# A change to a kernel

A Trainium2 kernel in raw Bass. Each change is traced through the code before it is run; then its result is given, and at the end why.

## The inputs

From the reference program:

~~~python
D_MODEL = 1024
BATCH = 1
SEQ = 256
DEPTH = 1
D_MIX = D_MODEL
N_MIXERS = 4
GROUP_W = D_MIX // N_MIXERS
CONF_KERNEL = 31
CONF_GROUPS = 4
GN_EPS = 1e-5
SCONV_KERNEL = 3
ATT_HEADS = 4
HEAD_DIM = GROUP_W // ATT_HEADS
MOBA_BLOCK = 256
MOBA_TOP_K = 3
Q_BLOCK = 128
LRU_BLOCKS = 4
LRU_BLOCK_W = GROUP_W // LRU_BLOCKS
LRU_CONV = 4
LRU_C = 8.0
D_FF = 4 * D_MODEL
RMS_EPS = 1e-6
CONF_COLS = 2 * GROUP_W
SC_COLS = 3 * GROUP_W
ATT_COLS = 3 * GROUP_W
LRU_COLS = 2 * GROUP_W
IN_COLS = CONF_COLS + SC_COLS + ATT_COLS + LRU_COLS
DEPTH_2 = 2
N_META = 16
N_A_LAYERS = DEPTH_2 // 2
N_B_LAYERS = DEPTH_2 - N_A_LAYERS
POOL_WINDOWS = (2, 4, 8, 16)
POOL_GROUP = D_MODEL // len(POOL_WINDOWS)
SB_HEADS = 16
SB_HEAD_DIM = D_MODEL // SB_HEADS
PEER_HEADS = 8
PEER_N_KEYS = 128
PEER_N_EXPERTS = PEER_N_KEYS * PEER_N_KEYS
PEER_TOPK = 16
PEER_QUERY_DIM = 256
PEER_HALF = PEER_QUERY_DIM // 2
PEER_CHUNK = 16
EPS = 1e-6
_drawn_inputs = setup_inputs
def setup_inputs(seed=0):
    out = dict(first_inputs(seed))
    for name, value in second_inputs(seed + 1).items():
        if name != "x":
            out[name + "_2"] = value
    return out
def setup_inputs(seed=0):
    import zlib
    import numpy as np
    out = dict(_drawn_inputs(seed))
    spreads = {}
    factors = {'conf_dw_b': 2.699,
     'conf_gn_b': 4.446,
     'lru_ba': 8.0,
     'lru_bx': 8.0,
     'norm_mix_2': 6.02,
     'norm_ffn_2': 3.685,
     'kv_norm_2': 6.039,
     'k_norm_2': 8.0,
     'q_norm_2': 8.0}
    for name, (base, spread) in spreads.items():
        noise = np.random.default_rng([zlib.crc32(name.encode()), seed]).standard_normal(out[name].shape)
        drawn = base * np.exp(spread * noise) if base else spread * noise
        out[name] = __import__('jax').numpy.asarray(drawn.astype(out[name].dtype))
    for name, factor in factors.items():
        out[name] = (out[name] * factor).astype(out[name].dtype)
    return out
~~~

## The kernel

This version passes the check below. Parts that the changes do not touch are left out, as marked.

~~~python
import math
from contextlib import ExitStack
import concourse.bass as bass
from concourse import mybir
F32, BF16 = mybir.dt.float32, mybir.dt.bfloat16
I32, U32 = mybir.dt.int32, mybir.dt.uint32
ALU = mybir.AluOpType
ACT = mybir.ActivationFunctionType
X = mybir.AxisListType.X
P = 128
BANK = 512
D = 1024
KD = D // P
T = 256
NT = T // P
META = 16
L = META + T
GW = 256
NC = GW // P
# ... lines 20 to 23 left out
ATT_H, HD = 4, 64
LRU_C = 8.0
EPS, GN_EPS = 1e-6, 1e-5
PH, KEYS, TOPK = 8, 128, 16
EXPERTS = KEYS * KEYS
RING = 8
RING_W = 6
DEEP = 8
NEG = -1.0e30
MASKED = -3.0e38
POOL_GROUPS = 4
V_CONF = 0
V_SC = V_CONF + CONF_K * NC
V_LRUW = V_SC + SC_K * NC
# ... lines 38 to 45 stand in the diff
def program(nc, x, vectors, w_in, lru_wa, lru_wx, w_out, post_mix_g, mlp_w1, mlp_w2, post_mlp_g, meta_tokens, norm_ffn,
            pool_w, pool_scale, w_kv, w_q, w_o, peer_wq, peer_keys, peer_uv, out):
    ctx = ExitStack()
    with ctx:
# ... lines 50 to 52 left out
        def S(name):
            if name not in named:
                named[name] = nc.alloc_semaphore(name=name)
                count[name] = 0
            return named[name]
# ... lines 58 to 63 left out
        def step(engine, instruction, signals):
            instruction.then_inc(S(signals), 1)
            count[signals] += 1
            engine.wait_ge(S(signals), count[signals])
        W = 16912
        big = sb("big", [P, W + 16384])
        h = sb("residual", [P, 3, D])
        hn = sb("normed", [P, NT, D])
        ua = sb("ua", [P, 18 * 256])
        sc = sb("sc", [P, 17 * 256])
        gb = sb("gain_rows", [P, 2, D])
        vec = sb("vectors", [P, VECS])
        ident = sb("ident", [P, P])
# ... lines 77 to 79 left out
        half_col = sb("half", [P, 1])
        stats = sb("stats", [P, 12])
        lam_s = sb("softplus_lam", [P, 6 * NC])
        lam8 = sb("minus_8_softplus", [P, NC])
        att_m = sb("att_m", [P, 2 * ATT_H])
# ... lines 85 to 87 left out
        four_times = sb("four_times", [P, KD, P])
# ... lines 89 to 95 left out
        half_i = sb("half_i", [P, 2, TOPK], U32)
        half_f = sb("half_f", [P, 2, TOPK])
# ... lines 98 to 100 left out
        picked = sb("picked", [P, 2, TOPK])
        expert = sb("expert", [P, DEEP, TOPK], U32)
# ... lines 103 to 110 left out
        def bank(b, n=1):
            return ps[:, BANK * b:BANK * (b + n)]
        def cut(ap, lo, a, b):
            return ap[:, lo:lo + a * b].rearrange("p (a b) -> p a b", a=a)
# ... lines 115 to 135 left out
        w1b = [cut(big, 4096, KD, CHUNK), cut(big, 8192, KD, CHUNK)]
        w2b = [cut(big, 12288, FT, D), cut(big, 0, FT, D)]
        h2t = cut(ua, 0, KD, T)
# ... lines 139 to 145 stand in the diff
        keys_t0 = gb[:, :, :].rearrange("p a (j n) -> p (a j) n", n=KEYS)
# ... lines 147 to 159 stand in the diff
        meta_scale, meta_gain = gb[0:META, 0, :], sc[0:META, 1536:1536 + D]
        meta_rows = sc[0:META, 2560:2560 + D]
# ... lines 162 to 180 left out
        q_in = cut(big, W + 12548, KD, P)
        wt_meta = cut(big, W + 13572, 2, 2 * P)
        qt1 = cut(big, W + 10368, 2 * PH, P)
# ... lines 184 to 195 stand in the diff
            step(act, nc.scalar.activation(scratch[0:rows], h[0:rows, t, :], ACT.Square,
                                           accum_out=stats[0:rows, t:t + 1]), "act_order")
            act_root_mean(act, rows, t, tag)
        def act_root_mean(act, rows, t, tag):
            step(act, nc.scalar.activation(stats[0:rows, 6 + t:7 + t], stats[0:rows, t:t + 1], ACT.Sqrt, scale=1.0 / D,
                                           bias=eps_col[0:rows]), tag + "_std")
        def act_squares_by_halves(act, t, ready, tag, scratch):
            for half in range(2):
                cols = slice(BANK * half, BANK * (half + 1))
                act.wait_ge(S(ready), half + 1)
                step(act, nc.scalar.activation(scratch[:, cols], h[:, t, cols], ACT.Square,
                                               accum_out=stats[:, (t, 5)[half]:(t, 5)[half] + 1]), "act_order")
                if half == 0:
                    step(act, nc.scalar.activation(stats[:, t:t + 1], stats[:, t:t + 1], ACT.Identity, scale=1.0 / D,
# ... lines 210 to 215 stand in the diff
        def zero_products(pe, n):
# ... lines 217 to 235 stand in the diff
        L0_UNITS = 16
        META_UNIT = len(UNITS)
        SPLIT, SLOTS = TOPK * L0_UNITS, TOPK * len(UNITS)
        SLOT_MOVES = 7 * TOPK
# ... lines 240 to 246 left out
            return sum(opens_group(i) for i in range(u + 1)) - 1
        def slots_done(engine, name, n):
# ... lines 249 to 255 stand in the diff
        def loaded(n):
            return S(f"pair{n % RING}_loaded{n // SPLIT}")
        def loads_of(n):
# ... lines 259 to 285 stand in the diff
                pe.wait_ge(S("q_out"), u)
            for p in range(2):
                last = nc.tensor.transpose(bank(6)[:, P * p:P * (p + 1)], q_rows[u % 2][:, P * p:P * (p + 1)], ident[:])
            last.then_inc(S("q_t"), 1)
        def query_columns_act(act, u):
# ... lines 291 to 293 left out
            nc.scalar.activation(q_cols[u % 2], bank(6)[:, 0:256], ACT.Copy).then_inc(S("q_out"), 1)
        def scores0_pe(pe, u):
            half = UNITS[u][3]
            pe.wait_ge(S("q_out"), u + 1)
            if u >= 1:
                pe.wait_ge(S("ffn0_scores_out"), u)
# ... lines 300 to 305 left out
        def scores0_act(act, u):
# ... lines 307 to 309 left out
            nc.scalar.activation(scores[:, u, :], bank(7)[:, 0:256], ACT.Copy).then_inc(S("ffn0_scores_out"), 1)
        FIRST = 2
        def peer_head_pe(pe, other_tile):
            pe.wait_ge(S("peer_wq0_loaded"), 32)
            queries_pe(pe, 0)
# ... lines 315 to 344 stand in the diff
                query_columns_pe(pe, u - 1)
            if u < L0_UNITS:
                queries_pe(pe, u)
# ... lines 348 to 358 left out
        def scores_ready(dve, u):
            if u == META_UNIT:
                return
            if u < L0_UNITS:
                dve.wait_ge(S("ffn0_scores_out"), u + 1)
# ... lines 364 to 366 left out
        HALF = TOPK // 2
        def first_experts(dve):
            v = nc.vector
            dve.wait_ge(S("ffn0_scores_done"), 1)
            for half in range(2):
                own = bank(7)[:, P * half:P * (half + 1)]
                v.max(half_v[:, half, 0:HALF], own)
# ... lines 374 to 380 stand in the diff
            v.tensor_tensor(sums.rearrange("p (i j) -> p i j", i=HALF), half_v[:, 0, 0:HALF].unsqueeze(2).broadcast_to(square),
                            half_v[:, 1, 0:HALF].unsqueeze(1).broadcast_to(square), ALU.add)
            dve.drain()
            v.max(best[:, 0, 0:HALF], sums)
            dve.drain()
# ... lines 386 to 392 stand in the diff
            v = nc.vector
# ... lines 394 to 412 left out
        def route(dve, u, stage):
            v = nc.vector
            meta = u == META_UNIT
            at, layer = (0, 0) if meta else (u % DEEP, UNITS[u][0])
# ... lines 417 to 441 left out
            if stage == 3:
# ... lines 443 to 459 left out
                if meta:
                    done(v.tensor_tensor(expert[:, 0, :], picked[:, 0, :], picked[:, 1, :], ALU.add))
                    done(v.tensor_scalar(picked[:, 0, :], picked[:, 0, :], 1.0, None, ALU.add))
                    done(v.tensor_tensor(expert[:, 1, :], picked[:, 0, :], picked[:, 1, :], ALU.add)
                         .then_inc(S("first_experts_ready"), 1))
# ... lines 465 to 489 left out
        def meta_gpsimd(pool):
            rows = peer_uv.rearrange("l e (w d) -> (l e w) d", w=2)
            for n in range(2 * TOPK):
                if n == 0:
                    pool.wait_ge(S("first_experts_ready"), 1)
                if n >= RING:
                    pool.wait_ge(S("meta_row_used"), n - RING + 1)
                nc.gpsimd.indirect_dma_start(
                    out=meta_ring[n % RING], out_offset=None, in_=rows,
                    in_offset=bass.IndirectOffsetOnAxis(ap=expert[:, n // TOPK, n % TOPK:n % TOPK + 1], axis=0))\
                    .then_inc(S(f"meta_row{n % RING}_loaded"), 16)
# ... lines 501 to 517 stand in the diff
                nc.gpsimd.indirect_dma_start(
                    out=pair_row(n), out_offset=None, in_=rows,
# ... lines 520 to 527 left out
        def repeat_columns(act, u):
            _, t, g, _ = UNITS[u]
            at = first_column(t) + TOK * g
            act.wait_ge(S("rows_ready"), group_of(u))
            act.wait_ge(S("ffn0_t_out"), 4)
# ... lines 533 to 559 left out
        def gates_exp(act, u):
            at = u % DEEP
            act.wait_ge(S("best_ready"), u + 1)
            nc.scalar.activation(gate[:, at, :], best[:, at, :], ACT.Exp, bias=neg_best[:, at:at + 1],
                                 accum_out=gate_sum[:, at:at + 1]).then_inc(S("gates_exp"), 1)
        def gates_of(dve, u):
            v = nc.vector
            at = u % DEEP
# ... lines 568 to 574 left out
        def slot_weight(act, n):
            a = nc.scalar
            u, k = n // TOPK, n % TOPK
            to = placed[:, n % RING, :]
# ... lines 579 to 585 left out
            a.activation(to, to, ACT.Copy, scale=gate[:, u % DEEP, k:k + 1]).then_inc(S(f"weights_ready{UNITS[u][0]}"), 1)
        def add_group(dve, u):
# ... lines 588 to 590 left out
            for par in range(2):
                slots_done(dve, "v_used", TOPK * (u + 1) - 1 + par)
                for half in range(2):
                    r = 2 * TOK * par + TOK * half
                    to = h[TOK * g:TOK * (g + 1), t, BANK * half:BANK * (half + 1)]
# ... lines 596 to 611 stand in the diff
            for s in range(units):
                for j in range(4):
                    ahead = j == 0 and s > 0 and opens_group(s)
                    if ahead:
                        routes_at(dve, s, j)
                    dots_of(dve, s, range(4 * j, 4 * j + 4))
                    if j == 1 and s >= 1 and closes_group(s - 1):
# ... lines 619 to 624 stand in the diff
                        gates_of(dve, s + 1)
            add_group(dve, units - 1)
        def peer_scalar(act):
            units = len(UNITS)
            gates_exp(act, 0)
            for s in range(units):
                for j in range(4):
                    x = 4 * s + j
                    for q in range(4):
                        slot_weight(act, 4 * x + q)
                        if q == 1:
                            late_queries_act(act, x)
                            for t in range(NT):
                                attend_act(act, t, x - ATTEND[t])
# ... lines 639 to 644 stand in the diff
                            repeat_columns(act, s + 1)
# ... lines 646 to 677 left out
        def product(pe, t, chunk, k, src, b, meta_bank=None):
# ... lines 679 to 690 left out
        def attend_pe(pe, t, i, q):
# ... lines 692 to 695 left out
            if i == 1 and q == 0:
                if t == 0:
                    pe.wait_ge(S("ffn0_scores_out"), L0_UNITS)
# ... lines 699 to 847 left out
        def attend_act(act, t, i):
# ... lines 849 to 858 left out
                                           accum_out=stats[0:rows, tile:tile + 1]), "act_order")
                    act_root_mean(act, rows, tile, "a")
            if i == AT_Q + 1:
# ... lines 862 to 865 left out
                a.activation(sq, bank(4, 2), ACT.Square).then_inc(S("a_raw"), 1)
            if i == AT_K + 1:
# ... lines 868 to 873 left out
                a.activation(sq, bank(6, 2), ACT.Square).then_inc(S("a_raw"), 1)
# ... lines 875 to 897 left out
            if i == AT_V + 1:
# ... lines 899 to 903 left out
                a.activation(hn[:, t, :], bank(6, 2), ACT.Copy).then_inc(S("a_v_out"), 1)
# ... lines 905 to 918 left out
            def weights_out(n):
# ... lines 920 to 926 left out
                a.activation(wt[:, n % 2, 0:width].rearrange("p (e n) -> p e n", e=2), both[:, :, 0:P * (t + 1)], ACT.Copy,
                             scale=0.5).then_inc(S("a_wt_out"), 1)
# ... lines 929 to 1058 left out
        with nc.Block(no_gpsimd_drain=True) as block:
# ... lines 1060 to 1293 left out
            def _(pe):
                m = nc.tensor
                def zero_products(b, n):
                    for _ in range(n):
                        m.matmul(cut(bank(b), 0, 4, P), zeros[:], zeros[:].unsqueeze(1).broadcast_to([P, 4, P]),
                                 start=True, stop=True)
# ... lines 1300 to 1310 left out
                m.transpose(bank(7)[:, P:P + n], grows[0:n, :], ident[0:n, 0:n]).then_inc(S("vectors_t"), 1)
# ... lines 1312 to 1400 left out
                                 start=(k == 0), stop=(k == KD - 1))
# ... lines 1402 to 1407 stand in the diff
            @block.sync
            def _(sp):
# ... lines 1410 to 1412 left out
                pool_v = pool_w[0].rearrange("g (k p) n -> p (g k) n", p=P)
# ... lines 1414 to 1419 stand in the diff
                sp.dma_start(meta_keys.rearrange("p j n -> p (j n)"), peer_keys[0]).then_inc(S("meta_keys_loaded"), 16)
# ... lines 1421 to 1431 left out
                sp.dma_start(wq_peer, wq_v).then_inc(S("peer_wq0_loaded"), 16)
# ... lines 1433 to 1441 stand in the diff
                kv_v, p_v = w_kv.rearrange("(k p) n -> k p n", p=P), peer_wq[1].rearrange("(k p) n -> k p n", p=P)
                q_v, o_v = (w[0].rearrange("(k p) n -> k p n", p=P) for w in (w_q, w_o))
                for c in range(NT * CHUNKS):
                    n, k = c % CHUNKS // KD, c % KD
                    if c == RING_W:
                        sp.wait_ge(S("experts_ready"), PH)
                        sp.dma_start(sc[:, 0:2 * PH * KEYS], peer_keys[1]).then_inc(S("keys1_loaded"), 16)
                    if c >= RING_W:
                        sp.wait_ge(S("w_used"), c - RING_W + 1)
                    src = (q_v[k], kv_v[k, :, 0:D], kv_v[k, :, D:2 * D], o_v[k], p_v[k, :, 0:D], p_v[k, :, D:2 * D])[n]
                    sp.dma_start(ring_w[c % RING_W], src).then_inc(S(f"w{c % RING_W}_loaded"), 16)
                out_v = out[0].rearrange("(t p) d -> p t d", p=P)
                for t in range(NT):
                    for g in range(QUADS):
                        r = slice(TOK * g, TOK * (g + 1))
                        sp.wait_ge(S("tile_out"), QUADS * (NT + t) + g + 1)
                        sp.dma_start(out_v[r, t, :], h[r, t, :]).then_inc(S("out_stored"), 16)
                sp.wait_ge(S("out_stored"), 16 * NT * QUADS)
# ... lines 1460 to 1493 left out
            def _(act):
# ... lines 1495 to 1497 left out
                def meta_act(q):
# ... lines 1499 to 1501 left out
                    if q == 13:
                        act.wait_ge(S("meta_best_ready"), 1)
                        a.activation(gate[:, 0, :], best[:, 0, :], ACT.Exp, bias=neg_best[:, 0:1],
                                     accum_out=gate_sum[:, 0:1]).then_inc(S("meta_exp"), 1)
# ... lines 1506 to 1510 left out
                for q in range(STEPS_MLP):
# ... lines 1512 to 1520 left out
                    a.activation(act2[:, q % FT, :], relu[:, q % 2, :], ACT.Square).then_inc(S("hidden_ready"), 1)
                    act.drain()
# ... lines 1523 to 1534 stand in the diff
            def _(dve):
                v = nc.vector
                step(dve, v.tensor_copy(iota16[:], iota16_i[:]), "dve_order")
# ... lines 1538 to 1540 left out
                step(dve, v.tensor_copy(ratio[:, 0, :], ratio_i[:]), "dve_order")
# ... lines 1542 to 1546 left out
                dve.wait_ge(S("bands_ready"), 3 * POOL_GROUPS)
                step(dve, v.tensor_tensor(meta_band, meta_band, ratio[0:META], ALU.mult), "dve_order")
                step(dve, v.tensor_tensor(meta_band, meta_band,
                                          ident[0:META, 0:META].unsqueeze(1).broadcast_to([META, POOL_GROUPS, META]),
                                          ALU.subtract), "meta_band_ready")
# ... lines 1552 to 1574 stand in the diff
                gain = vec[:, G_MIX0:G_MIX0 + KD].unsqueeze(2).broadcast_to([P, KD, META])
                v.tensor_tensor(meta_pooled, cut(meta_bank, 0, KD, META), gain, ALU.mult).then_inc(S("meta_pooled"), 1)
                dve.wait_ge(S("meta_gains_loaded"), 32)
                dve.wait_ge(S("meta_mixed"), 1)
                for g in range(POOL_GROUPS):
                    cols = slice(GW * g, GW * (g + 1))
# ... lines 1581 to 1604 left out
                for n in range(TOPK):
                    dve.wait_ge(S(f"meta_row{n % RING}_loaded"), 16 * (n // RING + 1))
# ... lines 1607 to 1611 left out
                step(dve, v.tensor_scalar(gate[:, 0, :], gate[:, 0, :], gate_sum[:, 0:1], None, ALU.mult), "dve_order")
                dve.wait_ge(S("meta_gelu"), 1)
                step(dve, v.tensor_tensor(weight[:], weight[:], gate[:, 0, :], ALU.mult), "dve_order")
                for k in range(TOPK):
                    n = TOPK + k
                    dve.wait_ge(S(f"meta_row{n % RING}_loaded"), 16 * (n // RING + 1))
                    row, scale = meta_ring[n % RING], weight[:, k:k + 1]
# ... lines 1619 to 1630 left out
                for k in range(2):
# ... lines 1632 to 1653 stand in the diff
                def seed(b, start):
                    return m.matmul(cut(bank(b), 0, 4, P), zeros[:], zeros[:].unsqueeze(1).broadcast_to([P, 4, P]),
                                    start=start, stop=not start)
                pe.wait_ge(S("h2_t"), 4)
                def up(q):
# ... lines 1659 to 1664 left out
                    for k in range(KD):
# ... lines 1666 to 1678 stand in the diff
                    return last
                def meta_pe(q):
                    if q == 1:
                        pe.wait_ge(S("meta_band_ready"), 1)
                        pe.wait_ge(S("pool_normed"), 1)
# ... lines 1684 to 1732 left out
                for q in range(STEPS_MLP):
# ... lines 1734 to 1736 left out
                    if q < STEPS_MLP - HELD:
                        down(q, range(NT)).then_inc(S("down_done"), 1)
# ... lines 1739 to 1790 stand in the diff
    import numpy as np
# ... lines 1792 to 1794 left out
    arrays, args = {}, []
# ... lines 1796 to 1802 stand in the diff
        else:
# ... lines 1804 to 1812 left out
~~~

## The check

Each version is built for the chip and then run in the instruction-level simulator with its race detector on. The run must end, and the outputs must be finite and agree with the reference within bounds. A version can fail by a data race, a semaphore race, a deadlock, NaN or inf, wrong values, a read of memory that it has not written, or a refusal by the build. The simulator fills memory that was never written with NaN and refuses most reads of bytes that still belong to an earlier tile.

## Change 1, to the kernel above

~~~diff
--- before.py
+++ after.py
@@ -38,8 +38,8 @@
 V_DWB = V_LRUW + LRU_K * NC
 V_GNG, V_GNB, V_LRUB, V_BA, V_BX, V_LAM = (V_DWB + NC * i for i in range(1, 7))
 V_CHAN = V_LAM + NC
-G_PREMIX, G_PREMLP, G_MIX0, G_KV, G_MIX1 = (V_CHAN + KD * i for i in range(5))
-V_GAIN = 5 * KD
+G_PREMIX, G_PREMLP, G_MIX0, G_KV, G_MIX1, G_FFN0 = (V_CHAN + KD * i for i in range(6))
+V_GAIN = 6 * KD
 V_K = V_CHAN + V_GAIN
 V_Q = V_K + 1
 VECS = V_Q + 1
@@ -139,7 +139,7 @@
         relu = cut(sc, 0, 2, T)
         act2 = cut(sc, 512, 4, T)
         early_up = cut(bank(7), 0, FT, P)
-        y_mlp = cut(ua, 0, NT, D)
+        y_gained = (ua[:, 0:D], sc[:, 2048:3072])
         KV0 = META + P
         QUADS = 4
         TOK = P // QUADS
@@ -147,13 +147,16 @@
         hnt = cut(big, 6144, KD, L)
         pooled = cut(big, 13312, KD, L)
         poolw = cut(big, 4096, 2 * POOL_GROUPS, GW)
-        scale_row, ffn0_row = hn[:, 1, :], big[:, 0:1024]
+        scale_row, ffn0_row = hn[:, 1, :], four_times[:, :, :].rearrange("p k n -> p (k n)")
         ffn0_rows, select = sc[:, 1024:2048], group_mean
         q_rows = [ua[:, 1024 + 256 * i:1280 + 256 * i] for i in range(2)]
         q_cols = [ua[:, 1536 + 256 * i:1792 + 256 * i] for i in range(2)]
         band, before = cut(ua, 2048, POOL_GROUPS, P), cut(ua, 2560, POOL_GROUPS, META)
         meta_before, meta_band = (cut(ua[0:META], 2624 + 64 * i, POOL_GROUPS, META) for i in range(2))
         hnm = ua[0:META, 2752:2752 + D]
+        pooled1, late_rows, early_rows = cut(ua, 2752, KD, P), sc[:, 2048:3072], sc[:, 3072:4096]
+        head_cols, band0 = cut(ua, 3776, KD, TOK), cut(ua, 4032, POOL_GROUPS, P)
+        head_scale, squares = att_m[:, 0:1], big[:, 8320:9344]
         meta_t, meta_pooled = (cut(ua, 3776 + P * i, KD, META) for i in range(2))
         meta_poolw = hn[:, :, :].rearrange("p t (a n) -> p (t a) n", n=GW)
         meta_keys = hn[:, :, :].rearrange("p t (j n) -> p (t j) n", n=KEYS)
@@ -184,12 +187,13 @@
         k_t, q_t = cut(ua, 0, KD, L), cut(ua, KD * L, KD, P)
         v_meta = gb[0:META, 1, :]
         keys_t1 = cut(sc, 0, 2 * PH, KEYS)
-        ring_at = [8320, 10368, 12416, 14464, 2048, 4096, 0]
+        ring_at = [8320, 10368, 12416, 14464, 2048, 0, None, 4096]
+        MOVING = 6
         early_slot, late_slot = hn[:, :, :].rearrange("p t d -> p (t d)"), big[:, W + 14336:W + 16384]
         X_TILES = [(P, t, META + P * t) for t in range(NT)]
         META_TILE = (META, NT, 0)
         def normed(t):
-            return (ffn0_rows, hn[:, 1, :])[t]
+            return (ffn0_rows, late_rows)[t]
         def tile_banks(t):
             return bank(2 * t, 2)
         def act_squares(act, rows, t, tag, scratch):
@@ -210,6 +214,14 @@
                                                    bias=eps_col[:]), "act_order")
             step(act, nc.scalar.activation(stats[:, 6 + t:7 + t], stats[:, 5:6], ACT.Sqrt, scale=1.0 / D,
                                            bias=stats[:, t:t + 1]), tag + "_std")
+        def half_squares(act, t, tag, source, ready):
+            for half in range(2):
+                ready(half)
+                step(act, nc.scalar.activation(squares[:, BANK * half:BANK * (half + 1)], source(half), ACT.Square,
+                                               accum_out=stats[:, (t, 5)[half]:(t, 5)[half] + 1]), tag + "_halves")
+            act.wait_ge(S(tag + "_bias"), 1)
+            step(act, nc.scalar.activation(stats[:, 6 + t:7 + t], stats[:, 5:6], ACT.Sqrt, scale=1.0 / D,
+                                           bias=stats[:, t:t + 1]), tag + "_std")
         def dve_inverse_rms(dve, n, rows, t, tag):
             dve.wait_ge(S(tag + "_std"), n + 1)
             step(dve, nc.vector.reciprocal(stats[0:rows, 9 + t:10 + t], stats[0:rows, 6 + t:7 + t]), "dve_order")
@@ -217,19 +229,26 @@
             for _ in range(n):
                 nc.tensor.matmul(cut(bank(4), 0, 4, P), zeros[:], zeros[:].unsqueeze(1).broadcast_to([P, 4, P]),
                                  start=True, stop=True)
-        def ffn0_transposes(pe, t):
-            pe.wait_ge(S("ffn0_normed"), t + 1)
-            for k in range(KD):
-                last = nc.tensor.transpose(bank(4 * t + k // 4)[:, P * (k % 4):P * (k % 4 + 1)],
-                                           normed(t)[:, P * k:P * (k + 1)], ident[:])
-                if k % 4 == 3:
-                    last.then_inc(S("ffn0_t"), 1)
-        def ffn0_transposes_out(dve, t):
+        def ffn0_transposes(pe, t, j, b):
+            for k in range(4 * j, 4 * j + 4):
+                last = nc.tensor.transpose(bank(b)[:, P * (k % 4):P * (k % 4 + 1)], normed(t)[:, P * k:P * (k + 1)], ident[:])
+            last.then_inc(S("ffn0_t"), 1)
+        def ffn0_transposes_out(dve, t, j, b):
             at = first_column(t)
-            for j in range(2):
-                dve.wait_ge(S("ffn0_t"), 2 * t + j + 1)
-                nc.vector.tensor_copy(hnt[:, 4 * j:4 * j + 4, at:at + P], cut(bank(4 * t + j), 0, 4, P))\
-                    .then_inc(S("ffn0_t_out"), 1)
+            dve.wait_ge(S("ffn0_t"), 2 * t + j + 1)
+            nc.vector.tensor_copy(hnt[:, 4 * j:4 * j + 4, at:at + P], cut(bank(b), 0, 4, P)).then_inc(S("ffn0_t_out"), 1)
+        def head_transposes(pe, j):
+            pe.wait_ge(S("h1"), j + 1)
+            for c in range(4):
+                k = 4 * j + c
+                last = nc.tensor.transpose(bank(j)[:, TOK * c:TOK * (c + 1)], h[0:TOK, 0, P * k:P * (k + 1)],
+                                           ident[0:TOK, 0:TOK])
+            last.then_inc(S("head_t"), 1)
+        def head_transposes_out(dve, j):
+            dve.wait_ge(S("head_t"), j + 1)
+            gain = vec[:, G_FFN0 + 4 * j:G_FFN0 + 4 * j + 4].unsqueeze(2).broadcast_to([P, 4, TOK])
+            nc.vector.tensor_tensor(head_cols[:, 4 * j:4 * j + 4, :], cut(bank(j), 0, 4, TOK), gain, ALU.mult)\
+                .then_inc(S("head_cols_ready"), 1)
         def tile_units(layer, t):
             return [(layer, t, g, half) for g in range(QUADS) for half in range(2)]
         UNITS = tile_units(0, 0) + tile_units(0, 1) + tile_units(1, 0) + tile_units(1, 1)
@@ -249,7 +268,7 @@
             layer = 0 if n <= SPLIT else 1
             engine.wait_ge(S(f"{name}{layer}"), n - SPLIT * layer)
         def pair_row(n):
-            if n % RING == RING - 1:
+            if n % RING == MOVING:
                 return early_slot if n < SLOT_MOVES else late_slot
             at = ring_at[n % RING]
             return big[:, at:at + 2 * D]
@@ -259,27 +278,47 @@
             return 16 * (n % SPLIT // RING + 1)
         rows_x = bank(2, 2)
         def ffn0_norm(dve, t):
-            dve_inverse_rms(dve, t, P, t, "ffn0")
+            dve.wait_ge(S("ffn0_std"), t + 1)
+            step(dve, nc.vector.reciprocal(stats[:, 9 + t:10 + t], stats[:, 6 + t:7 + t]), "ffn0_scale")
             step(dve, nc.vector.scalar_tensor_tensor(normed(t), h[:, t, :], stats[:, 9 + t:10 + t], ffn0_row,
                                                      ALU.mult, ALU.mult), "ffn0_normed")
+        def query_bank(u):
+            return bank(4 if u < 2 else 4 + u % 2)
         def queries_pe(pe, u):
             _, t, g, half = UNITS[u]
             at = first_column(t) + TOK * g
-            if u >= 2:
+            if u == 1:
+                pe.wait_ge(S("ffn0_t_out"), 2)
+            if u == 8:
+                pe.wait_ge(S("ffn0_t_out"), 4)
+            if u in (1, 2):
+                pe.wait_ge(S("q_rows_out"), u)
+            elif u == 3:
+                pe.wait_ge(S("h1"), 4)
+            elif u > 3:
                 pe.wait_ge(S("q_rows_out"), u - 1)
             for k in range(KD):
                 if u == 0 and k % 4 == 0:
-                    pe.wait_ge(S("ffn0_t_out"), k // 4 + 1)
+                    pe.wait_ge(S("head_cols_ready"), k // 4 + 1)
+                if u == 0 and k == 6:
+                    pe.wait_ge(S("ffn0_scale"), 1)
+                    nc.tensor.matmul(bank(5)[:, 0:1], select[:], stats[:, 9:10], start=True, stop=True)\
+                        .then_inc(S("scale_spread"), 1)
+                cols_k = head_cols[:, k, :] if u == 0 else hnt[:, k, at:at + TOK]
                 for j in range(QUADS):
                     cols = D * half + 256 * j
-                    last = nc.tensor.matmul(bank(4 + u % 2)[TOK * j:TOK * (j + 1), 0:256], hnt[:, k, at:at + TOK],
+                    last = nc.tensor.matmul(query_bank(u)[TOK * j:TOK * (j + 1), 0:256], cols_k,
                                             wq_peer[:, k, cols:cols + 256], start=(k == 0), stop=(k == KD - 1))
             last.then_inc(S("q_rows_done"), 1)
         def queries_act(act, u):
             act.wait_ge(S("q_rows_done"), u + 1)
             if u >= 2:
                 act.wait_ge(S("q_t"), u - 1)
-            nc.scalar.activation(q_rows[u % 2], bank(4 + u % 2)[:, 0:256], ACT.Copy).then_inc(S("q_rows_out"), 1)
+            if u == 0:
+                act.wait_ge(S("scale_spread"), 1)
+                step(act, nc.scalar.activation(head_scale, bank(5)[:, 0:1], ACT.Copy), "act_order")
+            nc.scalar.activation(q_rows[u % 2], query_bank(u)[:, 0:256], ACT.Copy, scale=head_scale if u == 0 else 1.0)\
+                .then_inc(S("q_rows_out"), 1)
         def query_columns_pe(pe, u):
             pe.wait_ge(S("q_rows_out"), u + 1)
             if u >= 1:
@@ -315,30 +354,36 @@
             query_columns_pe(pe, 0)
             pe.wait_ge(S("keys0_loaded"), 16)
             scores0_pe(pe, 0)
-            other_tile()
-            queries_pe(pe, 1)
-            pe.wait_ge(S("h1"), 4)
+            pe.wait_ge(S("ffn0_normed"), 1)
+            pe.wait_ge(S("gain1_used"), 2 * NT)
             for half in range(2):
                 last = nc.tensor.matmul(bank(2 + half), select[:], ffn0_rows[:, BANK * half:BANK * (half + 1)],
                                         start=True, stop=True)
             last.then_inc(S("rows_ready"), 1)
+            for j in range(2):
+                ffn0_transposes(pe, 0, j, j)
+            queries_pe(pe, 1)
             query_columns_pe(pe, 1)
             scores0_pe(pe, 1)
-            ffn0_transposes(pe, 1)
+            pe.wait_ge(S("ffn0_scores_out"), 2)
+            other_tile()
         def peer_head_act(act):
             act_squares_by_halves(act, 0, "h1", "ffn0", ua[:, 0:D])
             queries_act(act, 0)
             query_columns_act(act, 0)
+            act.wait_ge(S("x2"), 3)
+            act_squares(act, P, 1, "pool", ua[:, 0:D])
             scores0_act(act, 0)
-            act.wait_ge(S("h1"), 4)
-            act_squares(act, P, 1, "ffn0", sc[:, 3072:4096])
             queries_act(act, 1)
             query_columns_act(act, 1)
             scores0_act(act, 1)
         def late_queries_pe(pe, x):
             u = FIRST + x
-            if x == 0:
-                pe.wait_ge(S("ffn0_t_out"), 4)
+            if x in (2, 3):
+                pe.wait_ge(S("ffn0_normed"), 2)
+                if x == 3:
+                    pe.wait_ge(S("ffn0_t_out"), 3)
+                ffn0_transposes(pe, 1, x - 2, 1)
             if FIRST <= u - 2 < L0_UNITS:
                 scores0_pe(pe, u - 2)
             if FIRST <= u - 1 < L0_UNITS:
@@ -374,7 +419,10 @@
                 dve.drain()
                 v.max_index(half_i[:, half, 0:HALF], half_v[:, half, 0:HALF], own).then_inc(S("half_found"), 1)
                 dve.drain()
-            v.tensor_scalar(half_f[:, 0, 0:HALF], half_i[:, 0, 0:HALF], KEYS, None, ALU.mult)
+                if half == 0:
+                    v.tensor_scalar(half_f[:, 0, 0:HALF], half_i[:, 0, 0:HALF], KEYS, None, ALU.mult)
+            v.tensor_scalar(expert[:, 0, 0:1], half_i[:, 1, 0:1], half_f[:, 0, 0:1], None, ALU.add)\
+                .then_inc(S("first_experts_ready"), 1)
             v.tensor_copy(half_f[:, 1, 0:HALF], half_i[:, 1, 0:HALF])
             square = [P, HALF, HALF]
             sums = work[:, 2, 0:HALF * HALF]
@@ -386,7 +434,7 @@
             v.max_index(best_at[:, 0:HALF], best[:, 0, 0:HALF], sums)
             dve.drain()
             winners_to_experts(dve, 0, 0, HALF, HALF)
-            v.tensor_tensor(expert[:, 0, 0:HALF], picked[:, 0, 0:HALF], picked[:, 1, 0:HALF], ALU.add)\
+            v.tensor_tensor(expert[:, 0, 1:HALF], picked[:, 0, 1:HALF], picked[:, 1, 1:HALF], ALU.add)\
                 .then_inc(S("first_experts_ready"), 1)
             dve.drain()
         def winners_to_experts(dve, u, lo, hi, side):
@@ -501,17 +549,19 @@
         def peer_gpsimd(pool):
             rows = peer_uv.rearrange("l e d -> (l e) d")
             for n in range(SLOTS):
-                if n == 0:
-                    pool.wait_ge(S("first_experts_ready"), 2)
+                if n < 2:
+                    pool.wait_ge(S("first_experts_ready"), n + 2)
                 elif n == HALF or n % TOPK == 0:
                     pool.wait_ge(S("experts_ready"), n // TOPK + 1)
                 if n == 2:
+                    pool.wait_ge(S("mixed"), 2)
+                if n == 4:
+                    pool.wait_ge(S("mlp_done"), NT)
+                if n == MOVING:
+                    pool.wait_ge(S("pool_w_scaled"), 2)
+                if n == RING - 1:
                     pool.wait_ge(S("mixed"), 2 * NT)
-                if n == 6:
-                    pool.wait_ge(S("ffn0_normed"), 2)
-                if n == RING - 1:
-                    pool.wait_ge(S("ffn0_t"), 4)
-                if n == SLOT_MOVES + RING - 1:
+                if n == SLOT_MOVES + MOVING:
                     pool.wait_ge(S("q_rows_done"), L0_UNITS)
                 if n >= RING:
                     slots_done(pool, "v_used", n - RING + 1)
@@ -596,16 +646,15 @@
                     last = v.tensor_tensor(to, to, bank(group % 2)[r:r + TOK, :], ALU.add)
                 dve.drain()
             last.then_inc(S("tile_out"), 1)
-        def peer_vector(dve, other_tile):
-            v = nc.vector
+        def peer_vector(dve, other_norm, other_pooled, other_added):
             first_experts(dve)
-            other_tile()
+            for j in range(2):
+                ffn0_transposes_out(dve, 0, j, j)
+            other_norm()
             scores_ready(dve, 0)
-            route(dve, 0, 0)
-            route(dve, 0, 1)
-            ffn0_norm(dve, 1)
-            route(dve, 0, 2)
-            ffn0_transposes_out(dve, 1)
+            for stage in range(3):
+                route(dve, 0, stage)
+            other_pooled()
             route(dve, 0, 3)
             gates_of(dve, 0)
             units = len(UNITS)
@@ -619,6 +668,12 @@
                         add_group(dve, s - 1)
                     if not ahead:
                         routes_at(dve, s, j)
+                    if (s, j) == (0, 0):
+                        other_added()
+                    if (s, j) == (0, 1):
+                        ffn0_norm(dve, 1)
+                    if s == 0 and j >= 2:
+                        ffn0_transposes_out(dve, 1, j - 2, 1)
                     for t in range(NT):
                         attend_dve(dve, t, 4 * s + j - ATTEND[t])
                     if j == 3 and s + 1 < units:
@@ -639,6 +694,9 @@
                         if q == 3:
                             for t in range(NT):
                                 attend_y_act(act, t, x - ATTEND[t])
+                        if (s, j, q) == (0, 0, 3):
+                            act.wait_ge(S("h1"), 4)
+                            act_squares(act, P, 1, "ffn0", ua[:, 0:D])
                         if (j, q) == (3, 0) and s + 1 < units:
                             gates_exp(act, s + 1)
                         if (j, q) == (2, 2) and s + 1 < units and opens_group(s + 1):
@@ -1402,6 +1460,7 @@
                 x1_transposes(1)
                 zero_products(2, 6)
         forget({"gain0_loaded", "gain1_loaded", "meta_loaded", "w1_0_loaded", "w1_1_loaded", "w2_0_loaded", "h2_t", "dve_order", "act_order"})
+        MIXED = (0, 1), (1, 5)
         CHUNKS_MLP, STEPS_MLP = DFF // CHUNK, DFF // P
         AWAKE, HELD = 4, 2
         with nc.Block() as block:
@@ -1414,6 +1473,7 @@
                 sp.dma_start(meta_poolw, pool_v).then_inc(S("meta_poolw_loaded"), 16)
                 sp.dma_start(meta_scale, pool_scale[0].partition_broadcast(META)).then_inc(S("meta_gains_loaded"), 16)
                 sp.dma_start(meta_gain, norm_ffn[0].partition_broadcast(META)).then_inc(S("meta_gains_loaded"), 16)
+                sp.dma_start(ffn0_row, norm_ffn[0].partition_broadcast(P)).then_inc(S("ffn0_gain_loaded"), 16)
                 sp.dma_start(w2b[1], w2_v[:, FT:2 * FT, :]).then_inc(S("w2_1_loaded"), 16)
                 sp.dma_start(wq_peer, wq_v).then_inc(S("peer_wq0_loaded"), 16)
                 sp.wait_ge(S("meta_mixed"), 1)
@@ -1433,9 +1493,7 @@
                 sp.wait_ge(S("up_done"), DFF // P - FT)
                 sp.dma_start(scale_row, pool_scale[0].partition_broadcast(P)).then_inc(S("pool_w_loaded"), 16)
                 sp.dma_start(poolw, pool_v).then_inc(S("pool_w_loaded"), 16)
-                sp.wait_ge(S("mlp_done"), NT)
-                sp.dma_start(ffn0_row, norm_ffn[0].partition_broadcast(P)).then_inc(S("ffn0_gain_loaded"), 16)
-                sp.wait_ge(S("x2"), NT)
+                sp.wait_ge(S("gain1_used"), 2 * NT)
                 sp.dma_start(gb[:, :, :].rearrange("p a n -> p (a n)"), peer_keys[0]).then_inc(S("keys0_loaded"), 16)
                 sp.wait_ge(S("ffn0_scores_done"), L0_UNITS)
                 sp.dma_start(gb[:, 0, :], norm_ffn[1].partition_broadcast(P)).then_inc(S("gain0_loaded"), 16)
@@ -1523,12 +1581,13 @@
                     meta_act(q)
                 for t in range(NT):
                     act.wait_ge(S("mlp_done"), t + 1)
-                    step(act, a.activation(sc[:, 3072:3072 + D], bank(2 * t, 2), ACT.Square, accum_out=stats[:, t:t + 1]),
-                         "act_order")
-                    act_root_mean(act, P, t, "m")
-                for t in range(NT):
-                    act.wait_ge(S("x2"), t + 1)
-                    act_squares(act, P, t, "pool", ua[:, 0:D])
+                    if t == 0:
+                        half_squares(act, 0, "m", lambda half: bank(half), lambda half: half and act.wait_ge(S("gain1_used"), 1))
+                        half_squares(act, 0, "pool", lambda half: h[:, 0, BANK * half:BANK * (half + 1)],
+                                     lambda half: act.wait_ge(S("x2"), half + 1))
+                    else:
+                        step(act, a.activation(squares, bank(2, 2), ACT.Square, accum_out=stats[:, 1:2]), "act_order")
+                        act_root_mean(act, P, 1, "m")
                 peer_head_act(act)
                 peer_scalar(act)
             @block.vector
@@ -1552,23 +1611,29 @@
                 def pool_norm(n, rows, t, to):
                     dve_inverse_rms(dve, n, rows, t, "pool")
                     step(dve, v.tensor_scalar(to, h[0:rows, t, :], stats[0:rows, 9 + t:10 + t], None, ALU.mult), "pool_normed")
-                def scaled(t):
+                def gained(t, half):
+                    cols = slice(BANK * half, BANK * (half + 1))
+                    step(dve, v.tensor_tensor(y_gained[t][:, cols], bank(2 * t + half), gb[:, 1, cols], ALU.mult), "gain1_used")
+                def half_bias(t, tag):
+                    dve.wait_ge(S(tag + "_halves"), 1)
+                    v.tensor_scalar(stats[:, t:t + 1], stats[:, t:t + 1], 1.0 / D, EPS, ALU.mult, ALU.add)                        .then_inc(S(tag + "_bias"), 1)
+                def added(t, parts):
                     dve_inverse_rms(dve, t, P, t, "m")
-                    step(dve, v.scalar_tensor_tensor(y_mlp[:, t, :], bank(2 * t, 2), stats[:, 9 + t:10 + t], gb[:, 1, :],
-                                                     ALU.mult, ALU.mult), "dve_order")
-                def added(t):
-                    step(dve, v.tensor_tensor(h[:, t, :], h[:, t, :], y_mlp[:, t, :], ALU.add), "x2")
+                    n = D // parts
+                    for i in range(parts):
+                        cols = slice(n * i, n * (i + 1))
+                        step(dve, v.scalar_tensor_tensor(h[:, t, cols], y_gained[t][:, cols], stats[:, 9 + t:10 + t],
+                                                         h[:, t, cols], ALU.mult, ALU.add), "x2")
                 def pooled_out(t, j):
                     dve.wait_ge(S("pool_done"), 2 * t + j + 1)
                     at = first_column(t)
                     gain = vec[:, G_MIX0 + 4 * j:G_MIX0 + 4 * j + 4].unsqueeze(2).broadcast_to([P, 4, P])
-                    v.tensor_tensor(pooled[:, 4 * j:4 * j + 4, at:at + P], cut(bank(6 + j), 0, 4, P), gain, ALU.mult)\
-                        .then_inc(S("pooled"), 1)
-                def add_mixed(t):
-                    for half in range(2):
-                        cols = slice(BANK * half, BANK * (half + 1))
-                        dve.wait_ge(S("mixed"), 2 * t + half + 1)
-                        step(dve, v.tensor_tensor(h[:, t, cols], h[:, t, cols], bank(2 * t + half), ALU.add), "h1")
+                    to = pooled1[:, 4 * j:4 * j + 4, :] if t else pooled[:, 4 * j:4 * j + 4, at:at + P]
+                    v.tensor_tensor(to, cut(bank(6 + j), 0, 4, P), gain, ALU.mult).then_inc(S("pooled"), 1)
+                def add_mixed(t, half):
+                    cols = slice(BANK * half, BANK * (half + 1))
+                    dve.wait_ge(S("mixed"), 2 * t + half + 1)
+                    step(dve, v.tensor_tensor(h[:, t, cols], h[:, t, cols], bank(MIXED[t][half]), ALU.add), "h1")
                 meta_h = h[0:META, NT, :]
                 pool_norm(0, META, NT, hnm)
                 dve.wait_ge(S("meta_pool_done"), 1)
@@ -1632,22 +1697,38 @@
                     v.tensor_tensor(own[:, :, k, :], own[:, :, k, :], scale_row.rearrange("p (g n) -> p g n", n=GW), ALU.mult)\
                         .then_inc(S("pool_w_scaled"), 1)
                 dve.wait_ge(S("gain1_loaded"), 16)
-                scaled(0)
-                added(0)
-                scaled(1)
-                pool_norm(1, P, 0, hn[:, 0, :])
-                added(1)
-                pooled_out(0, 0)
-                pooled_out(0, 1)
-                dve.wait_ge(S("pool_w_scaled"), 2)
-                pool_norm(2, P, 1, hn[:, 1, :])
-                add_mixed(0)
-                pooled_out(1, 0)
+                dve.wait_ge(S("mlp_done"), 1)
+                gained(0, 1)
+                half_bias(0, "m")
+                gained(0, 0)
+                added(0, 2)
+                dve.wait_ge(S("bands_ready"), 11 * POOL_GROUPS)
+                half_bias(0, "pool")
+                dve_inverse_rms(dve, 1, P, 0, "pool")
+                for j in range(2):
+                    groups = slice(2 * j, 2 * j + 2)
+                    v.tensor_scalar(band0[:, groups, :], band[:, groups, :], stats[:, 9:10], None, ALU.mult)\
+                        .then_inc(S("band_scaled"), 1)
+                step(dve, v.tensor_scalar(early_rows, h[:, 0, :], stats[:, 9:10], None, ALU.mult), "pool_normed")
+                for j in range(2):
+                    pooled_out(0, j)
+                add_mixed(0, 0)
+                dve.wait_ge(S("m_std"), 2)
+                for half in range(2):
+                    gained(1, half)
+                head_transposes_out(dve, 0)
+                add_mixed(0, 1)
+                head_transposes_out(dve, 1)
                 dve.wait_ge(S("ffn0_gain_loaded"), 16)
                 ffn0_norm(dve, 0)
-                pooled_out(1, 1)
-                ffn0_transposes_out(dve, 0)
-                peer_vector(dve, lambda: add_mixed(1))
+                added(1, 1)
+                def other_pooled():
+                    for j in range(2):
+                        pooled_out(1, j)
+                def other_added():
+                    for half in range(2):
+                        add_mixed(1, half)
+                peer_vector(dve, lambda: pool_norm(2, P, 1, late_rows), other_pooled, other_added)
             @block.tensor
             def _(pe):
                 m = nc.tensor
@@ -1666,13 +1747,13 @@
                         last = m.matmul(bank(4 + q % UP_BANKS)[:, first:T], w1b[c % 2][:, k, P * (q % FT):P * (q % FT + 1)],
                                         h2t[:, k, first:T], start=(k == 0), stop=(k == KD - 1))
                     last.then_inc(S("up_done"), 1)
-                def down(q, tiles):
+                def down(q, tiles, halves=(0, 1)):
                     c = q // FT
                     if q % FT == 0:
                         pe.wait_ge(S(f"w2_{c % 2}_loaded"), 16 * (c // 2 + 1))
                     pe.wait_ge(S("hidden_ready"), q + 1)
                     for t in tiles:
-                        for half in range(2):
+                        for half in halves:
                             last = m.matmul(bank(2 * t + half), act2[:, q % FT, P * t:P * (t + 1)],
                                             w2b[c % 2][:, q % FT, BANK * half:BANK * (half + 1)],
                                             start=(q == 0), stop=(q == STEPS_MLP - 1))
@@ -1739,52 +1820,57 @@
                     else:
                         last = down(q, (0,))
                 last.then_inc(S("mlp_done"), 1)
-                for q in range(STEPS_MLP - HELD, STEPS_MLP):
-                    last = down(q, (1,))
-                last.then_inc(S("mlp_done"), 1)
                 def pool_meta():
                     for k in range(KD):
                         to = bank(6 + k // 4)[:, P * (k % 4):P * (k % 4) + META]
                         m.matmul(to, hnm[:, P * k:P * (k + 1)], meta_before[:, k // 2, :], start=False, stop=False)
                 def pool_sums(t):
+                    src, weights = (h[:, 0, :], band0) if t == 0 else (late_rows, band)
                     for k in range(KD):
                         cols = slice(P * k, P * (k + 1))
                         to = bank(6 + k // 4)[:, P * (k % 4):P * (k % 4 + 1)]
-                        last = m.matmul(to, hn[:, t, cols], band[:, k // 2, :], start=(t > 0), stop=(t == 0 and k % 4 == 3))
+                        if t == 0 and k % 4 == 0:
+                            pe.wait_ge(S("band_scaled"), k // 4 + 1)
+                        last = m.matmul(to, src[:, cols], weights[:, k // 2, :], start=(t > 0), stop=(t == 0 and k % 4 == 3))
                         if t:
-                            last = m.matmul(to[:, 0:META], hn[:, 0, cols], before[:, k // 2, :], start=False, stop=True)
+                            last = m.matmul(to[:, 0:META], early_rows[:, cols], before[:, k // 2, :], start=False, stop=True)
                         if k == 3:
                             last.then_inc(S("pool_done"), 1)
                     last.then_inc(S("pool_done"), 1)
-                def pool_products(t):
+                def pool_products(t, groups):
                     at = first_column(t)
-                    for g in range(POOL_GROUPS):
+                    for g in groups:
                         pe.wait_ge(S("pooled"), 2 * t + g // 2 + 1)
                         for k in range(2):
-                            last = m.matmul(tile_banks(t)[:, GW * g:GW * (g + 1)], pooled[:, 2 * g + k, at:at + P],
+                            src = pooled1[:, 2 * g + k, :] if t else pooled[:, 2 * g + k, at:at + P]
+                            last = m.matmul(bank(MIXED[t][g // 2])[:, GW * (g % 2):GW * (g % 2 + 1)], src,
                                             poolw[:, 2 * g + k, :], start=(k == 0), stop=(k == 1))
                         if g % 2 == 1:
                             last.then_inc(S("mixed"), 1)
+                def other_tile():
+                    pe.wait_ge(S("pool_normed"), 3)
+                    pool_sums(1)
+                    pool_products(1, range(POOL_GROUPS))
+                for q in range(STEPS_MLP - HELD, STEPS_MLP - 1):
+                    down(q, (1,))
                 pe.wait_ge(S("bands_ready"), 11 * POOL_GROUPS)
                 pe.wait_ge(S("masks_ready"), 9)
                 pe.wait_ge(S("meta_out"), QUADS)
                 for b in range(6, 8):
                     seed(b, True)
                 pool_meta()
-                zero_products(pe, AWAKE)
-                pe.wait_ge(S("pool_normed"), 2)
+                down(STEPS_MLP - 1, (1,), (0,))
                 pool_sums(0)
+                down(STEPS_MLP - 1, (1,), (1,)).then_inc(S("mlp_done"), 1)
                 pe.wait_ge(S("pool_w_scaled"), 2)
-                pool_products(0)
-                pe.wait_ge(S("pool_normed"), 3)
-                pool_sums(1)
-                zero_products(pe, 7)
-                ffn0_transposes(pe, 0)
-                zero_products(pe, 3)
-                peer_head_pe(pe, lambda: pool_products(1))
+                pool_products(0, (0, 1, 2))
+                head_transposes(pe, 0)
+                pool_products(0, (3,))
+                head_transposes(pe, 1)
+                peer_head_pe(pe, other_tile)
                 peer_tensor(pe)
 _VECTORS = ["conf_dw_w", "sconv_w", "lru_conv_w", "conf_dw_b", "conf_gn_g", "conf_gn_b", "lru_conv_b", "lru_ba", "lru_bx",
-            "lru_lam", "pre_mix_g", "pre_mlp_g", "norm_mix_2", "kv_norm_2", "norm_mix_2", "k_norm_2", "q_norm_2"]
+            "lru_lam", "pre_mix_g", "pre_mlp_g", "norm_mix_2", "kv_norm_2", "norm_mix_2", "norm_ffn_2", "k_norm_2", "q_norm_2"]
 _INS = ["x", "vectors", "w_in", "lru_wa", "lru_wx", "w_out", "post_mix_g", "mlp_w1", "mlp_w2", "post_mlp_g", "meta_tokens_2",
         "norm_ffn_2", "pool_w_2", "pool_scale_2", "w_kv_2", "w_q_2", "w_o_2", "peer_wq_2", "peer_keys_2", "peer_uv_2"]
 def kernel(**inputs):
@@ -1796,7 +1882,7 @@
     for name in _INS:
         if name == "vectors":
             rows = [np.asarray(inputs[v]) for v in _VECTORS]
-            rows[12], rows[14] = rows[12][0:1], rows[14][1:2]
+            rows[12], rows[14], rows[15] = rows[12][0:1], rows[14][1:2], rows[15][0:1]
             a = np.concatenate([np.tile(v.reshape(-1), P // HD) if v.size == HD else v.reshape(-1) for v in rows]).reshape(VECS, P)
         elif name == "peer_uv_2":
             a = np.concatenate([np.asarray(inputs["peer_u_2"]), np.asarray(inputs["peer_v_2"])], axis=2)
~~~

### Trace

1. Hunks in order.
- Vector table: `G_FFN0` added, `V_GAIN` 40 to 48.
- Aliases: `y_gained`, `ffn0_row` onto `four_times`, `pooled1`, `late_rows`, `early_rows`, `head_cols`, `band0`, `head_scale`, `squares`.
- Ring: moving slot 7 to 6; base 4096 goes to slot 7.
- ACT: `half_squares` with semaphores `m_halves`, `m_bias`, `pool_halves`, `pool_bias`.
- PE: `head_transposes` in banks 0 and 1; transposes take a bank argument.
- Queries: `query_bank`, `scale_spread` in bank 5, new waits.
- `peer_head_pe`, `peer_head_act`, `late_queries_pe` reordered.
- `first_experts`: slot 0's index is published early.
- `peer_gpsimd`: waits moved.
- `peer_vector`: three callbacks; `peer_scalar`: tile 1 squares at (0,0,3).
- `MIXED` banks, sync DMAs, ACT and DVE tails, `down` halves, pool products, the host's vector rows.

2. Layout in `ua` (4608 columns). `band` is 2048..2560, `before` to 2624, meta bands to 2752, `hnm` to 3776, `meta_t`/`meta_pooled` to 4032. `pooled1` is 2752..3776, `head_cols` 3776..4032, `band0` 4032..4544, in bounds. Is `hnm` still read when `pooled1` is written? `pooled_out(1, j)` waits `pool_done` 3 and 4, behind `pool_meta` on the in-order PE. No.

3. `sc`: `late_rows` equals `y_gained[1]`. `added(1,1)` reads it, then `pool_norm(2, P, 1, late_rows)` overwrites it on the same engine, after a `step`. `ffn0_norm(1)` overwrites it again, after DVE waited `pool_done` 4, so `pool_sums(1)` has read it. `ffn0_rows` overlaps `act2` (512..1536); its writer follows the wait on `m_std` 2, which implies `mlp_done` 2. That order holds.

4. `ffn0_row` now lives in `four_times`. Who else writes it? The name and shape [P, KD, P] suit `repeat_columns`, whose body is left out. Its printed waits include `ffn0_t_out` 4, and the fourth increment follows `ffn0_normed` 2, the last read of `ffn0_row`. The load comes first, and DVE waits `ffn0_gain_loaded`. Closed for that writer; other hidden uses are not settled by the printed lines.

5. Tile 0's norm. ACT half 0 reads bank 0 while `gained(0, 1)` reads bank 1. ACT half 1 needs `gain1_used` 1; `gained(0, 0)` follows `half_bias`, which waits `m_halves` 1. So the two readers never share a bank, the collision the Trainium skill's PSUM page warns of even for reads. ACT waits `m_bias` before the Sqrt. `x2` becomes 1, 2 from `added(0,2)` and 3 from `added(1,1)`; ACT waits 1, 2 and later 3. `squares` (8320..9344) lies in `w1b[1]`, whose readers precede `mlp_done` 1.

6. Can the PE stall in `pool_sums(0)` while DVE needs `mlp_done` 2? DVE reaches `band_scaled` through `m_std` 1 and `pool_std` 2. ACT produces both in the t == 0 branch, before waiting for `mlp_done` 2. `pool_std` is 1 for meta, 2, then 3, matching n = 0, 1, 2. No cycle. `hidden_ready` 32 has been waited for by tile 0's held steps, so the seeds do not precede that wait.

7. Pool arithmetic: tokens are the contraction partitions, so scaling `band` rows by 1/rms and streaming raw `h` equals the old normed product. The tile 0 write of `h` by `add_mixed(0, 0)` waits `mixed` 1, later on the PE than `pool_sums(0)`. `early_rows` serves tile 1's `before` term; `pool_normed` 3 covers it.

8. Banks 0 and 1. Groups 0 and 1 fill bank 0 and group 2 half of bank 1. `head_transposes(0)` writes bank 0 after `h1` 1, hence after DVE read it. Group 3 finishes bank 1; `head_transposes(1)` waits `h1` 2. DVE's sequence `head_transposes_out(0)`, `add_mixed(0,1)`, `head_transposes_out(1)` matches. `ffn0_transposes(0, j, j)` follows `head_cols_ready` 2.

9. Query 0 uses gained raw columns, so the missing factor is each token's 1/rms. `ffn0_scale` 1 precedes the `select` matmul, and ACT applies `head_scale` after a `step`. Its bank 5 is not touched by the four quadrant groups in bank 4. `G_FFN0` is after `G_MIX1`, and `norm_ffn_2` is inserted as row 15 after the second `norm_mix_2`, cut to its first layer: order and length agree.

10. Query banks: u = 0, 1, 2 in bank 4, waiting `q_rows_out` 1 and 2; u = 3 takes bank 5 after `h1` 4, when DVE has read `MIXED[1][1]`; u = 4 waits `q_rows_out` 3. Unit 8, the first of tile 1, waits `ffn0_t_out` 4. Banks 2 and 3 for `rows_x` wait `gain1_used` 4, and DVE waited `m_std` 2 before that.

11. `other_tile`: banks 6 and 7 are free, since `scores0_pe(1)` waited `q_out` 2 and PE then waits `ffn0_scores_out` 2. DVE's earlier read of bank 7 is followed by `half_found`; DVE's `pool_normed` 3 also comes after `first_experts`. Bank 1 is free after `ffn0_t_out` 2, bank 5 after `q_rows_out` 1. Later transposes into bank 6 follow `pooled` 4.

12. Suspected deadlock around (0,0). DVE needs slots 0 to 3 and then `mixed` 4; PE's `other_tile` needs `pooled` 4, issued before `route(dve, 0, 3)`. ACT at (0,0,3) waits `h1` 4, which DVE gives after dots 0..3. DVE at (0,1) needs `ffn0_std` 2 from that ACT point; PE at x == 2 needs `ffn0_normed` 2; DVE at j == 2 needs `ffn0_t` 3; PE at x == 3 needs `ffn0_t_out` 3. Each arrow points back to finished work.

13. Bank 1 is reused by these late transposes and, through `bank(group % 2)`, by group 1 starting at s = 2 (x = 8). `queries_pe(8)` at x = 6 has waited `ffn0_t_out` 4. Closed.

14. Gathers. `first_experts_ready` runs 1 (meta), 2, 3; n = 0 waits 2 and n = 1 waits 3. The early write touches only `expert[:, 0, 0:1]` and the later one in `first_experts` 1:HALF, so the latter does not overwrite the gather's index. Index = first half's best times 128 plus the second's; the pair (0,0) is the largest sum, so it equals slot 0. Drains separate `half_f` from its use.

15. Slots: 0 (8320) follows all `squares` uses; 2 and 3 overlap `pooled`, waiting `mixed` 2; 4 and 5 wait `mlp_done` 2; 6 is `hn`, waiting `pool_w_scaled` 2, the last read of `scale_row`; 7 is `poolw`, waiting `mixed` 4. The move: n = 110 is the last early one, n = 118 the first late one, and 112 + 6 = 118 has the wait. `keys0` into `gb` waits `gain1_used` 4, after the last gain read.

16. No fault stands. The riskiest access is bank 1, passed among MLP, pool, transposes and group sums; `if u == 8: pe.wait_ge(S("ffn0_t_out"), 4)` closes its last handover. Hidden uses of `four_times` and semaphore totals leave some doubt. The forecast is a pass.

Verdict before the run: it passes the check (chance of passing: 77 in 100).

### Result

The version passed the check. It also gave the right result on a Trainium2 chip.

## Why change 1 passed

A near version failed with a data race:

~~~text
RaceCondition: Single-core race (core 0)
WRITE(ua) without proper synchronization with prior op READ(ua) which is DVE instruction #295, but this WRITE is only synchronized with DVE instructions through #292.
[cut]
~~~

From that version to this one:

~~~diff
--- before.py
+++ after.py
@@ -140,5 +140,5 @@
         act2 = cut(sc, 512, 4, T)
         early_up = cut(bank(7), 0, FT, P)
-        y_mlp = cut(ua, 0, NT, D)
+        y_gained = (ua[:, 0:D], sc[:, 2048:3072])
         KV0 = META + P
         QUADS = 4
@@ -1614,5 +1614,5 @@
                 def gained(t, half):
                     cols = slice(BANK * half, BANK * (half + 1))
-                    step(dve, v.tensor_tensor(y_mlp[:, t, cols], bank(2 * t + half), gb[:, 1, cols], ALU.mult), "gain1_used")
+                    step(dve, v.tensor_tensor(y_gained[t][:, cols], bank(2 * t + half), gb[:, 1, cols], ALU.mult), "gain1_used")
                 def half_bias(t, tag):
                     dve.wait_ge(S(tag + "_halves"), 1)
@@ -1623,5 +1623,5 @@
                     for i in range(parts):
                         cols = slice(n * i, n * (i + 1))
-                        step(dve, v.scalar_tensor_tensor(h[:, t, cols], y_mlp[:, t, cols], stats[:, 9 + t:10 + t],
+                        step(dve, v.scalar_tensor_tensor(h[:, t, cols], y_gained[t][:, cols], stats[:, 9 + t:10 + t],
                                                          h[:, t, cols], ALU.mult, ALU.add), "x2")
                 def pooled_out(t, j):
~~~

The riskiest storage is tile 1's gained MLP output. `added(1, 1)` now runs after `ffn0_norm(dve, 0)`, while query 0 needs only `head_cols_ready` 2 and `ffn0_scale` 1 from DVE, so ACT can write `q_rows[0]`, which is `ua` 1024..1280, before `added(1, 1)` has read its input. `y_gained = (ua[:, 0:D], sc[:, 2048:3072])` keeps that input out of `ua`; its later overwrite by `late_rows` is DVE work behind the `step` wait of `added`.

In the near version `y_mlp[:, 1, :]` is `ua` 1024..2048. From `ffn0_norm(0)` DVE issues a reciprocal (`ffn0_scale`), the product, the reciprocal of `added`, then the product that reads `y_mlp`. If #292 is the first, the read is the fourth, #295: the message's two ids. The writer is not named; it is likely the `q_rows[0]` activation, ordered through `ffn0_scale` only.

Before the change the same buffer was safe: `added(1)` came on DVE before `ffn0_norm(dve, 0)`, and the first query waited for `ffn0_t_out` after that.

The rule, that a write must be ordered after an earlier read on another engine, comes from the message; which wait covers which read comes from the code.

The trace in hindsight. One detail above is false: step 7 has raw `h` streaming, but `src[:, cols]` is the stationary operand of `m.matmul` and `band0` is the one that streams; the equality it draws still holds. Step 3 comes closest to the deciding point: it places tile 1's gained output in `sc` and follows its overwrite by `late_rows`. It does not say why `ua` would fail, and step 2's map of `ua` begins at 2048, leaving out `q_rows` and `q_cols` at 1024..2048. Step 12's chain of waits and step 15's slots (110, then 118) recount correctly. Steps 4 and 13 lean on left-out lines: the writer of `four_times`, and the group sums with `opens_group`. The simulator pass settles both doubts for the checker, and the right result on the chip shows no harm there in that run.

To carry over. When a change lets another engine start earlier on a partial signal, recheck every buffer that engine overwrites against reads the first engine issues after that signal, including reads of an alias under another name.
